# A change to a kernel

A Trainium2 kernel in raw Bass. Each change is traced through the code before it is run; then its result is given, and at the end why.

## The inputs

From the reference program:

~~~python
D_MODEL = 1024
BATCH = 1
SEQ = 1024
DEPTH = 1
DEC_BATCH = 1
DEC_SEQ = 64
PAST_LEN = 1024
CHUNK = 64
HEAD_DIM = 64
N_HEADS = (D_MODEL // 2) // HEAD_DIM
ATT_DIM = N_HEADS * HEAD_DIM
CONV_DIM = D_MODEL // 2
CONV_W = 3
MIX_DIM = ATT_DIM + CONV_DIM
IN_DIM = 4 * ATT_DIM + N_HEADS + 4 * CONV_DIM
SPLIT_POINTS = (ATT_DIM, 2 * ATT_DIM, 3 * ATT_DIM, 4 * ATT_DIM, 4 * ATT_DIM + N_HEADS,
                4 * ATT_DIM + N_HEADS + CONV_DIM, 4 * ATT_DIM + N_HEADS + 2 * CONV_DIM,
                4 * ATT_DIM + N_HEADS + 3 * CONV_DIM)
Q_BLOCK = 128
ATTN_SCALE = HEAD_DIM ** -0.5
EPS = 1e-6
NEG = -1e30
kernel_name = "fox_shortconv_parallel_hybrid_step"
_drawn_inputs = setup_inputs
def setup_inputs(seed: int = 0) -> dict:
    key = jax.random.key(seed)
    ks = jax.random.split(key, 16)
    f32 = jnp.float32
    x_prompt = jax.random.normal(ks[0], (BATCH, SEQ, D_MODEL), f32)
    x_sample = jax.random.normal(ks[1], (DEC_BATCH, DEC_SEQ, D_MODEL), f32)
    cache_k = jax.random.normal(ks[2], (DEPTH, DEC_BATCH, PAST_LEN, N_HEADS, HEAD_DIM), f32)
    cache_v = jax.random.normal(ks[3], (DEPTH, DEC_BATCH, PAST_LEN, N_HEADS, HEAD_DIM), f32)
    cache_logf = jax.nn.log_sigmoid(3.0 + jax.random.normal(ks[4], (DEPTH, DEC_BATCH, PAST_LEN, N_HEADS), f32))
    state_conv = 0.5 * jax.random.normal(ks[5], (DEPTH, DEC_BATCH, CONV_W - 1, CONV_DIM), f32)
    norm_g = 1.0 + 0.01 * jax.random.normal(ks[6], (DEPTH, D_MODEL), f32)
    w_in = jax.random.normal(ks[7], (DEPTH, D_MODEL, IN_DIM), f32) * D_MODEL ** -0.5
    b_f = jax.random.uniform(ks[8], (DEPTH, N_HEADS), f32, minval=1.0, maxval=6.0)
    q_norm_g = 1.0 + 0.01 * jax.random.normal(ks[9], (DEPTH, HEAD_DIM), f32)
    k_norm_g = 1.0 + 0.01 * jax.random.normal(ks[10], (DEPTH, HEAD_DIM), f32)
    conv_w = jax.random.normal(ks[11], (DEPTH, CONV_W, CONV_DIM), f32) * CONV_W ** -0.5
    att_out_g = 1.0 + 0.01 * jax.random.normal(ks[12], (DEPTH, ATT_DIM), f32)
    conv_out_g = 1.0 + 0.01 * jax.random.normal(ks[13], (DEPTH, CONV_DIM), f32)
    w_out = jax.random.normal(ks[14], (DEPTH, MIX_DIM, D_MODEL), f32) * (0.5 * MIX_DIM ** -0.5)
    return {"x_prompt": x_prompt, "x_sample": x_sample, "cache_k": cache_k, "cache_v": cache_v,
            "cache_logf": cache_logf, "state_conv": state_conv, "norm_g": norm_g, "w_in": w_in,
            "b_f": b_f, "q_norm_g": q_norm_g, "k_norm_g": k_norm_g, "conv_w": conv_w,
            "att_out_g": att_out_g, "conv_out_g": conv_out_g, "w_out": w_out}
def setup_inputs(seed=0):
    import zlib
    import numpy as np
    out = dict(_drawn_inputs(seed))
    spreads = {}
    factors = {'cache_logf': 27.115,
     'state_conv': 9.285,
     'norm_g': 3.817,
     'q_norm_g': 8.0,
     'k_norm_g': 5.107,
     'att_out_g': 64.0,
     'conv_out_g': 64.0}
    for name, (base, spread) in spreads.items():
        noise = np.random.default_rng([zlib.crc32(name.encode()), seed]).standard_normal(out[name].shape)
        drawn = base * np.exp(spread * noise) if base else spread * noise
        out[name] = __import__('jax').numpy.asarray(drawn.astype(out[name].dtype))
    for name, factor in factors.items():
        out[name] = (out[name] * factor).astype(out[name].dtype)
    return out
~~~

## The kernel

This version passes the check below. Parts that the changes do not touch are left out, as marked.

~~~python
from contextlib import ExitStack
import concourse.bass as bass
from concourse import mybir
ALU = mybir.AluOpType
ACT = mybir.ActivationFunctionType
AX = mybir.AxisListType.X
F32 = mybir.dt.float32
F32R = mybir.dt.float32r
BF16 = mybir.dt.bfloat16
P = 128
DM = 1024
KD = DM // P
NH = 8
HD = 64
AD = NH * HD
CD = 512
CJ = CD // P
SEQ = 1024
NS = 64
PAST = 1024
TOK = SEQ + NS
NT = 9
PB = SEQ // P
NB = 2 * PB + 1
NEW = PB
EPS = 1e-6
CUTS = [(0, 384), (384, 384), (768, 320)]
COL_F = 4 * AD
COL_B, COL_C, COL_H, COL_G = (COL_F + NH + i * CD for i in range(4))
def rows(i):
    return P if i < PB else NS
def build(nc, x_prompt, x_sample, cache_k, cache_v, cache_logf, state_conv, norm_g, w_in, b_f,
# ... lines 33 to 36 left out
    with ctx:
        at = [16512]
        def keep(name, shape, dt):
            size = 2 if dt == BF16 else 4
            for n in shape[1:]:
                size *= n
            t = nc.alloc_sbuf_tensor_at(name, shape, dt, offset=at[0])
            at[0] += (size + 31) // 32 * 32
            return t
        ident = keep("ident", [P, P], F32)
# ... lines 47 to 76 left out
        before = keep("before", [P, NB, NH], F32)
# ... lines 78 to 85 left out
        den = keep("den", [P, 2, NT], F32)
        rden = keep("rden", [P, 2, NT], F32)
        qn = keep("qn", [P, NT, AD], F32)
# ... lines 89 to 93 left out
        def place(first):
            spot = [first]
            def put(name, shape, dt):
                size = 4
                for n in shape[1:]:
                    size *= n
                t = nc.alloc_sbuf_tensor_at(name, shape, dt, offset=spot[0])
                spot[0] += (size + 31) // 32 * 32
                assert spot[0] <= 229368, (name, spot[0])
                return t
            return put, spot
        put, spot = place(early)
# ... lines 106 to 112 left out
        put, spot = place(stage)
# ... lines 114 to 120 left out
        put, spot = place(w_lo_at - half)
        u_cv = put("u_cv", [P, TOK + 4], F32)
        assert spot[0] <= w_lo_at
        put, spot = place(w_lo_at + half)
        y_cv = put("y_cv", [P, TOK + 2], F32)
        assert spot[0] <= w_lo_at + 2 * half
        put, spot = place(w_lo_at + 3 * half)
# ... lines 128 to 131 left out
        put, spot = place(spot[0])
        z_ss = put("z_ss", [P, TOK], F32)
        x_res, y_part, y_out, mix_f, a_sq = kn[:, 0:2, :], kn[:, 2, :], kn[:, 3:5, :], kn[:, 5:7, :], kn[:, 7, :]
        put, spot = place(stage)
        k_raw = put("k_raw", [P, PB, HD], F32)
        v_raw = put("v_raw", [P, NB, HD], F32)
        k_sp = put("k_sp", [P, NB, 3, HD], F32R)
        q_sp = put("q_sp", [P, NT, 4, HD], F32R)
        v_sp = put("v_sp", [P, NB, 2 * HD], F32R)
        kqT = put("kqT", [P, 2, 2 * (NB + NT), P], F32R)
        prob = put("prob", [P, 2, TOK], F32)
        pT_hi = [put(f"pT_hi{i}", [P, n * 256], F32R) for i, n in enumerate((6, 8))]
        pT_lo = [put(f"pT_lo{i}", [P, n * 256], F32R) for i, n in enumerate((6, 8))]
        o_sum = put("o_sum", [HD, 256], F32)
        ps = ctx.enter_context(nc.psum_tensor("ps", [P, 8, 512], F32))
        ps_r = ps[:, :, :].bitcast(F32R)
        bank_kq = ps[:, 6, :].rearrange("p (b n) -> p b n", n=P)
        all_scores = ps[:, 0:4, :].rearrange("p b n -> p (b n)")
        STEPS = NT * NH
        CHUNKS = 5
        GROUPS = 13
        T_GROUPS = [[list(range(b, min(b + 4, i + 1))) for b in range(0, i + 1, 4)] for i in range(PB)] + [
            [list(range(8)), [8]]]
        T_BEFORE = [sum(len(g) for g in T_GROUPS[:i]) for i in range(NT)]
        T_HEAD = sum(len(g) for g in T_GROUPS)
        assert T_HEAD % 2 == 0 and 4 * GROUPS == 2 * (NB + NT)
        def item_shape(i):
            return (P, (i + 1) * P) if i < PB else (NS, PAST + NS)
        def scores(i):
            return all_scores[:, (i % 2) * 1024:] if i < PB else all_scores
        def t_src(i, g):
            n = T_BEFORE[i] + g
            nb = len(T_GROUPS[i][g])
            if i < PB:
                return ps[:, 4 + n % 2, 0:nb * P].rearrange("p (b q) -> p b q", q=P)
            return ps[:, 4 + n % 2, :] if g == 0 else ps[0:NS, 4 + n % 2, 0:NS]
        def t_dst(pair, i, g):
            t, b = pair[(i // 2) % 2], T_GROUPS[i][g]
            if i < PB:
                q0 = (i % 2) * P
                return t[:, :].rearrange("p (b q) -> p b q", q=256)[:, b[0]:b[-1] + 1, q0:q0 + P]
            return t[:, 0:8 * NS] if g == 0 else t[0:NS, 8 * NS:9 * NS]
        def takes_at(s):
            h, i = divmod(s, NT)
            if i == 0:
                return [(h - 1, 4)] if h else []
            return [(h, i // 2 - 1)] if i % 2 == 0 and s < STEPS else []
        def puts_at(s):
            h, i = divmod(s, NT)
            if i == 0:
                return [(h - 1, 3)] if h else []
            return [(h, i // 2 - 1)] if i % 2 and i > 1 and s < STEPS else []
        def kq_at(i):
            return [g for g in (2 * i - 2, 2 * i - 1) if 0 <= g < GROUPS]
        sems = {}
        def sem(name):
            if name not in sems:
                sems[name] = ctx.enter_context(nc.semaphore(name))
            return sems[name]
        s_const, s_first, s_wfl, s_ga, s_vpad, s_lastu2 = (sem(n) for n in "s_const s_first s_wfl s_ga s_vpad s_lastu2".split())
# ... lines 192 to 212 left out
        UN = len(units)
        def unit_w(t, u):
            return t[:, (u % 2) * 1024:(u % 2 + 1) * 1024].rearrange("p (k n) -> p k n", k=KD)
# ... lines 216 to 218 left out
        s_uC, s_uH, s_uB, s_uG, s_uA = (sem(n) for n in "s_uC s_uH s_uB s_uG s_uA".split())
        s_fT, s_fsb, s_fn, s_lf, s_lfst, s_cum, s_negc, s_clf = (sem(n) for n in "s_fT s_fsb s_fn s_lf s_lfst s_cum s_negc s_clf".split())
        s_zv, s_zsq, s_zss, s_zsum, s_zg, s_lastu, s_cst = (sem(n) for n in "s_zv s_zsq s_zss s_zsum s_zg s_lastu s_cst".split())
        s_kr, s_vr = sem("s_kr"), sem("s_vr")
        s_khi, s_klo, s_vhi, s_vlo, s_ccol = (sem(n) for n in "s_khi s_klo s_vhi s_vlo s_ccol".split())
        s_pt, s_evA, s_evV = sem("s_pt"), sem("s_evA"), sem("s_evV")
        s_S, s_max, s_exp, s_T, s_Thi, s_Tlo = (sem(n) for n in "s_S s_max s_exp s_T s_Thi s_Tlo".split())
        s_O, s_Ocp, s_Osum, s_Ot, s_att, s_rden = (sem(n) for n in "s_O s_Ocp s_Osum s_Ot s_att s_rden".split())
        s_hd = sem("s_hd")
        s_pad = sem("s_pad")
        s_mT, s_mf, s_mhi, s_mlo = (sem(n) for n in "s_mT s_mf s_mhi s_mlo".split())
        s_zhi, s_zlo = sem("s_zhi"), sem("s_zlo")
# ... lines 231 to 234 left out
        WORDER = [4, 5, 6, 7, 0, 1, 2, 3]
        NCONST = 9
        @block.sync
        def _(sp):
            def load_x(i):
                if i >= 2:
                    sp.wait_ge(s_hn, i - 1)
                sp.dma_start(xt[0:rows(i), i % 2, :], x_all[i]).then_inc(s_x[i % 2], 16)
            def load_w(c, k):
                if c:
                    sp.wait_ge(s_wlo, (c - 1) * KD + k + 1)
                sp.dma_start(w_raw[:, k * 512:(k + 1) * 512], w_rows[:, k, c * 512:(c + 1) * 512]).then_inc(s_w[k], 16)
# ... lines 247 to 290 left out
            for h in range(NH):
                if h == 0:
                    sp.wait_ge(s_upe, 3 * UN)
                else:
                    sp.wait_ge(s_klo, 3 * h)
                sp.dma_start(k_raw[:, :, :], cache_k[0, 0, :, h, :].rearrange("(b p) d -> p b d", p=P)).then_inc(s_kr, 16)
                if h:
                    sp.wait_ge(s_vlo, h)
                sp.dma_start(v_raw[:, 0:PB, :], v_prompt[0, 0, :, h, :].rearrange("(b p) d -> p b d", p=P)).then_inc(s_vr, 16)
                sp.dma_start(v_raw[0:NS, NEW, :], v_sample[0, 0, :, h, :]).then_inc(s_vr, 16)
                sp.dma_start(v_raw[:, NEW + 1:NB, :], cache_v[0, 0, :, h, :].rearrange("(b p) d -> p b d", p=P)).then_inc(s_vr, 16)
            def load_wo(n, k):
                b = WORDER[k]
                if n:
                    sp.wait_ge(s_wlo4, k + 1)
                elif k == 0:
                    sp.wait_ge(s_att, CHUNKS * NH)
                sp.dma_start(w_raw[:, k * 512:(k + 1) * 512], wo_rows[:, b, n * 512:(n + 1) * 512]).then_inc(s_wo[k], 16)
            def load_res(e):
                n, i = divmod(e, NT)
                if e >= 2:
                    sp.wait_ge(s_y1, e - 1)
                sp.dma_start(x_res[0:rows(i), e % 2, :], x_all[i][:, n * 512:(n + 1) * 512]).then_inc(s_xr[e % 2], 16)
            def store_y(e):
                n, i = divmod(e, NT)
                sp.wait_ge(s_y2, e + 1)
                sp.dma_start(y_dst[i][:, n * 512:(n + 1) * 512], y_out[0:rows(i), e % 2, :]).then_inc(s_yst[e % 2], 16)
# ... lines 318 to 334 left out
        def _(act):
            def square_x(i):
                r = rows(i)
                act.wait_ge(s_x[i % 2], 16 * (i // 2 + 1))
                act.activation(ps[0:r, 4:6, :].rearrange("p b n -> p (b n)"), xt[0:r, i % 2, :], ACT.Square,
                               accum_out=x_ss[0:r, i:i + 1]).then_inc(s_xsq, 1)
                act.wait_ge(s_xsq, i + 1)
                act.activation(x_rms[0:r, i:i + 1], x_ss[0:r, i:i + 1], ACT.Sqrt, scale=1.0 / DM,
                               bias=eps_c[0:r, :]).then_inc(s_xrms, 1)
            def w_high(c, k):
                act.wait_ge(s_w[k], 16 * (c + 1))
                if c:
                    if k < KD - 1:
                        act.wait_ge(s_wused, (c - 1) * (KD - 1) + k + 1)
                    else:
                        act.wait_ge(s_pn, c * NT)
                act.copy(w_hi[:, k * 512:(k + 1) * 512], w_raw[:, k * 512:(k + 1) * 512]).then_inc(s_whi, 1)
            def h_high(i):
                r = rows(i)
                act.wait_ge(s_hT, i + 1)
                act.copy(h_hi[:, :, i * P:i * P + r],
                         ps[:, 2 * (i % 2):2 * (i % 2) + 2, :].rearrange("p b (k t) -> p (b k) t", t=P)[:, :, 0:r]
                         ).then_inc(s_hhi, 1)
# ... lines 358 to 370 left out
            def root(e):
                r = rows(e % NT)
                act.wait_ge(s_ss, e + 1)
                act.activation(qk_rms[0:r, e, :], qk_ss[0:r, e, :], ACT.Sqrt, scale=1.0 / HD,
                               bias=eps_c[0:r, :]).then_inc(s_rt, 1)
# ... lines 376 to 404 left out
            def unit_high(u):
                act.wait_ge(s_uw[u % 2], 16 * (u // 2 + 1))
                act.wait_ge(s_pn, 3 * NT)
                if u >= 2:
                    act.wait_ge(s_upe, 3 * (u - 1))
                act.copy(unit_w(w_hi, u), unit_w(w_raw, u)).then_inc(s_uhi, 1)
# ... lines 411 to 451 left out
            def split_high(h):
                if h:
                    act.wait_ge(s_pt, GROUPS * h)
                else:
                    act.wait_ge(s_upe, 3 * UN)
                    act.wait_ge(s_zg, CJ)
                cols = slice(h * HD, (h + 1) * HD)
                act.copy(k_sp[:, 0:NT, 1, :], kn[:, :, cols]).then_inc(s_khi, 1)
                act.copy(q_sp[:, :, 0:2, :], qn[:, :, cols].unsqueeze(2).to_broadcast([P, NT, 2, HD])).then_inc(s_khi, 1)
                act.wait_ge(s_kr, 16 * (h + 1))
                act.copy(k_sp[:, NT:NB, 1, :], k_raw[:, :, :]).then_inc(s_khi, 1)
            def v_high(h):
                if h:
                    act.wait_ge(s_O, CHUNKS * h)
                act.wait_ge(s_vr, 48 * (h + 1))
                if h == 0:
                    act.wait_ge(s_vpad, 1)
                act.copy(v_sp[:, :, 0:HD], v_raw[:, :, :]).then_inc(s_vhi, 1)
            def spread(h, g):
                if g % 2 == 0:
                    act.wait_ge(s_pt, GROUPS * h + g + 1)
                    if g == 0 and h >= 2:
                        act.wait_ge(s_S, NT * (h - 1))
                    act.copy(kqT[:, h % 2, 4 * g:4 * g + 4, :], bank_kq).then_inc(s_evA, 1)
            def soft(h, i):
                act.wait_ge(s_max, NT * h + i + 1)
                if h or i >= 2:
                    act.wait_ge(s_T, T_HEAD * h + (T_BEFORE[i - 1] if i >= 2 else 0))
                r, nk = item_shape(i)
                act.activation(prob[0:r, i % 2, 0:nk], scores(i)[0:r, 0:nk], ACT.Exp,
                               bias=neg_max[0:r, i % 2:i % 2 + 1], accum_out=den[0:r, h % 2, i:i + 1]).then_inc(s_exp, 1)
            def t_part(h, i):
                c = i // 2
                for g in range(len(T_GROUPS[i])):
                    act.wait_ge(s_T, T_HEAD * h + T_BEFORE[i] + g + 1)
                    if i % 2 == 0 and g == 0 and c >= 2:
                        act.wait_ge(s_O, CHUNKS * h + c - 1)
                    elif i == 0 and g == 0 and h:
                        act.wait_ge(s_O, CHUNKS * h)
                    act.copy(t_dst(pT_hi, i, g), t_src(i, g)).then_inc(s_Thi, 1)
            def o_take(h, c):
                act.wait_ge(s_O, CHUNKS * h + c + 1)
                if c == 4:
                    act.wait_ge(s_rden, CHUNKS * h + 5)
                    act.wait_ge(s_Ot, 4 * (h + 1))
                    act.activation(o_sum[:, 0:HD], ps[0:NS, 7, 0:HD], ACT.Copy,
                                   scale=rden[0:NS, h % 2, PB:NT]).then_inc(s_Ocp, 1)
                else:
                    if h or c:
                        act.wait_ge(s_att, CHUNKS * h + c)
                    act.copy(o_sum[:, :], ps[0:HD, 7, 0:256]).then_inc(s_Ocp, 1)
            split_high(0)
            for g in range(GROUPS):
                spread(0, g)
            v_high(0)
            soft(0, 0)
            for s in range(STEPS + 1):
                h, i = divmod(s, NT)
                if s + 1 < STEPS:
                    soft(*divmod(s + 1, NT))
                if s < STEPS:
                    t_part(h, i)
                for c_h, c in takes_at(s):
                    o_take(c_h, c)
                if s < STEPS and i == 0 and h + 1 < NH:
                    split_high(h + 1)
                if s < STEPS and h + 1 < NH:
                    for g in kq_at(i):
                        spread(h + 1, g)
                if s < STEPS and i == 0 and h:
                    v_high(h)
            act.wait_ge(s_att, CHUNKS * NH)
            def z_high(i):
                r = rows(i)
                act.copy(h_hi[:, CJ:KD, i * P:i * P + r], zg[:, :, i * P:i * P + r]).then_inc(s_zhi, 1)
            def wo_high(n, k):
                act.wait_ge(s_wo[k], 16 * (n + 1))
                if n and k < KD - 1:
                    act.wait_ge(s_wo_used, k + 1)
                elif n:
                    act.wait_ge(s_y, NT)
                act.copy(w_hi[:, k * 512:(k + 1) * 512], w_raw[:, k * 512:(k + 1) * 512]).then_inc(s_whi4, 1)
            def mix_high(i):
                r = rows(i)
                act.wait_ge(s_mf, i + 1)
                act.copy(h_hi[:, 0:CJ, i * P:i * P + r],
                         mix_f[:, i % 2, :].rearrange("p (j t) -> p j t", j=CJ)[:, :, 0:r]).then_inc(s_mhi, 1)
# ... lines 539 to 556 left out
        def _(pool):
# ... lines 558 to 572 left out
            def split_low(h):
                cols = slice(h * HD, (h + 1) * HD)
                pool.wait_ge(s_khi, 3 * h + 1)
                pool.tensor_tensor(k_sp[:, 0:NT, 0, :], kn[:, :, cols], k_sp[:, 0:NT, 1, :].bitcast(F32), ALU.subtract).then_inc(s_klo, 1)
                pool.wait_ge(s_khi, 3 * h + 2)
                pool.tensor_tensor(q_sp[:, :, 2, :], qn[:, :, cols], q_sp[:, :, 0, :].bitcast(F32), ALU.subtract).then_inc(s_klo, 1)
                pool.wait_ge(s_khi, 3 * h + 3)
                pool.tensor_tensor(k_sp[:, NT:NB, 0, :], k_raw[:, :, :], k_sp[:, NT:NB, 1, :].bitcast(F32), ALU.subtract).then_inc(s_klo, 1)
            def v_low(h):
                pool.wait_ge(s_vhi, h + 1)
                pool.tensor_tensor(v_sp[:, :, HD:2 * HD], v_raw[:, :, :], v_sp[:, :, 0:HD].bitcast(F32), ALU.subtract).then_inc(s_vlo, 1)
            split_low(0)
            v_low(0)
            for h in range(1, NH):
                split_low(h)
                v_low(h)
            for n in range(2):
                for k in range(KD):
                    b = slice(k * 512, (k + 1) * 512)
                    pool.wait_ge(s_whi4, n * KD + k + 1)
                    pool.tensor_tensor(w_lo[:, b], w_raw[:, b], w_hi[:, b].bitcast(F32), ALU.subtract).then_inc(s_wlo4, 1)
        @block.vector
        def _(dve):
            done = [0]
            def link(ins):
                done[0] += 1
                ins.then_inc(s_dv, 1)
                dve.wait_ge(s_dv, done[0])
# ... lines 601 to 605 left out
            def normalise(i):
                r = rows(i)
                dve.wait_ge(s_xrms, i + 1)
                link(dve.reciprocal(x_inv[0:r, i:i + 1], x_rms[0:r, i:i + 1]))
                if i >= 2:
                    dve.wait_ge(s_hT, i - 1)
                dve.scalar_tensor_tensor(out=hn[0:r, i % 2, :], in0=xt[0:r, i % 2, :], scalar=x_inv[0:r, i:i + 1],
                                         in1=g_x[0:r, :], op0=ALU.mult, op1=ALU.mult).then_inc(s_hn, 1)
            def h_low(i):
                r = rows(i)
                dve.wait_ge(s_hhi, i + 1)
                cols = slice(i * P, i * P + r)
                dve.tensor_tensor(h_lo[:, :, cols],
                                  ps[:, 2 * (i % 2):2 * (i % 2) + 2, :].rearrange("p b (k t) -> p (b k) t", t=P)[:, :, 0:r],
                                  h_hi[:, :, cols].bitcast(F32), ALU.subtract).then_inc(s_hlo, 1)
            def sums(e):
                r = rows(e % NT)
                dve.wait_ge(s_ev, e + 1)
                dve.tensor_reduce(qk_ss[0:r, e, :], sq[0:r, e % 2, :].rearrange("p (h d) -> p h d", h=NH), AX,
                                  ALU.add).then_inc(s_ss, 1)
            def norm(e):
                c, i = divmod(e, NT)
                r = rows(i)
                t, g = (qn, g_q) if c == 0 else (kn, g_k)
                v = t[0:r, i, :].rearrange("p (h d) -> p h d", h=NH)
                dve.wait_ge(s_rt, e + 1)
                link(dve.reciprocal(qk_inv[0:r, e, :], qk_rms[0:r, e, :]))
                if c == 0:
                    link(dve.tensor_scalar(qk_inv[0:r, e, :], qk_inv[0:r, e, :], HD ** -0.5, None, ALU.mult))
                link(dve.tensor_tensor(v, v, qk_inv[0:r, e, :].unsqueeze(2).to_broadcast([r, NH, HD]), ALU.mult))
                dve.tensor_tensor(v, v, g[0:r, :].unsqueeze(1).to_broadcast([r, NH, HD]), ALU.mult).then_inc(s_norm, 1)
# ... lines 637 to 691 left out
            for u, (kind, j, _) in enumerate(units):
                bank = 3 * (u % 2)
                if kind == "h":
# ... lines 695 to 710 left out
                    W = TOK + 2
# ... lines 712 to 743 left out
            dve.reciprocal(z_inv[:, 0:PB], z_rms[:, 0:PB]).then_inc(s_inv, 1)
            dve.reciprocal(z_inv[0:NS, PB:NT], z_rms[0:NS, PB:NT]).then_inc(s_inv, 1)
            def c_cols(h):
                if h:
                    dve.wait_ge(s_pt, GROUPS * h)
                else:
                    dve.memset(v_raw[NS:P, NEW, :], 0.0).then_inc(s_vpad, 1)
                    dve.wait_ge(s_pad, 3)
                    dve.wait_ge(s_negc, 1)
                dve.tensor_copy(k_sp[:, :, 2, 0:2], neg_c2[:, :, h, :].bitcast(F32)).then_inc(s_ccol, 1)
            def spread(h, g):
                if g % 2:
                    dve.wait_ge(s_pt, GROUPS * h + g + 1)
                    if g == 1 and h >= 2:
                        dve.wait_ge(s_S, NT * (h - 1))
                    dve.tensor_copy(kqT[:, h % 2, 4 * g:4 * g + 4, :], bank_kq).then_inc(s_evV, 1)
            def top(h, i):
                dve.wait_ge(s_S, NT * h + i + 1)
                if h or i >= 2:
                    dve.wait_ge(s_exp, NT * h + (i - 1 if i >= 2 else 0))
                r, nk = item_shape(i)
                dve.tensor_reduce(neg_max[0:r, i % 2:i % 2 + 1], scores(i)[0:r, 0:nk], AX, ALU.max, negate=True).then_inc(s_max, 1)
            def t_part(h, i):
                c = i // 2
                for g in range(len(T_GROUPS[i])):
                    dve.wait_ge(s_Thi, T_HEAD * h + T_BEFORE[i] + g + 1)
                    dve.tensor_tensor(t_dst(pT_lo, i, g), t_src(i, g), t_dst(pT_hi, i, g).bitcast(F32),
                                      ALU.subtract).then_inc(s_Tlo, 1)
            def o_take(h, c):
                if c == 4:
                    dve.wait_ge(s_exp, NT * (h + 1))
                    dve.reciprocal(rden[0:NS, h % 2, PB:NT], den[0:NS, h % 2, PB:NT]).then_inc(s_rden, 1)
                    dve.wait_ge(s_rden, CHUNKS * h + 5)
                    dve.wait_ge(s_Ocp, CHUNKS * h + 5)
                    dve.scalar_tensor_tensor(out=qn[0:NS, PB, h * HD:(h + 1) * HD], in0=ps[0:NS, 7, HD:2 * HD],
                                             scalar=rden[0:NS, h % 2, PB:NT], in1=o_sum[:, 0:HD],
                                             op0=ALU.mult, op1=ALU.add).then_inc(s_att, 1)
                    return
                dve.wait_ge(s_exp, NT * h + 2 * c + 2)
                dve.reciprocal(rden[:, h % 2, 2 * c:2 * c + 2], den[:, h % 2, 2 * c:2 * c + 2]).then_inc(s_rden, 1)
                dve.wait_ge(s_Ocp, CHUNKS * h + c + 1)
                dve.tensor_tensor(o_sum[:, :], ps[HD:P, 7, 0:256], o_sum[:, :], ALU.add).then_inc(s_Osum, 1)
            def o_put(h, c):
                dve.wait_ge(s_Ot, 4 * h + c + 1)
                dve.wait_ge(s_rden, CHUNKS * h + c + 1)
                dve.tensor_tensor(qn[:, 2 * c:2 * c + 2, h * HD:(h + 1) * HD],
                                  ps[:, 7, 256:384].rearrange("p (i d) -> p i d", i=2),
                                  rden[:, h % 2, 2 * c:2 * c + 2].unsqueeze(2).to_broadcast([P, 2, HD]),
                                  ALU.mult).then_inc(s_att, 1)
            c_cols(0)
            for g in range(GROUPS):
                spread(0, g)
            top(0, 0)
            for s in range(STEPS + 1):
                h, i = divmod(s, NT)
                if s + 1 < STEPS:
                    top(*divmod(s + 1, NT))
                for c_h, c in puts_at(s):
                    o_put(c_h, c)
                if s < STEPS:
                    t_part(h, i)
                for c_h, c in takes_at(s):
                    o_take(c_h, c)
                if s < STEPS and i == 0 and h + 1 < NH:
                    c_cols(h + 1)
                if s < STEPS and h + 1 < NH:
                    for g in kq_at(i):
                        spread(h + 1, g)
            def z_low(i):
                cols = slice(i * P, i * P + rows(i))
                dve.wait_ge(s_zhi, i + 1)
                dve.tensor_tensor(h_lo[:, CJ:KD, cols], zg[:, :, cols], h_hi[:, CJ:KD, cols].bitcast(F32), ALU.subtract).then_inc(s_zlo, 1)
            def mix(i):
                r = rows(i)
                cols = slice(i * P, i * P + r)
                m = mix_f[:, i % 2, :].rearrange("p (j t) -> p j t", j=CJ)[:, :, 0:r]
                dve.wait_ge(s_mT, i + 1)
                dve.tensor_tensor(m, ps[:, i % 2, :].rearrange("p (j t) -> p j t", j=CJ)[:, :, 0:r], silu_a[:, :, cols],
                                  ALU.mult).then_inc(s_mf, 1)
            def mix_low(i):
                r = rows(i)
                cols = slice(i * P, i * P + r)
                m = mix_f[:, i % 2, :].rearrange("p (j t) -> p j t", j=CJ)[:, :, 0:r]
                dve.wait_ge(s_mhi, i + 1)
                dve.tensor_tensor(h_lo[:, 0:CJ, cols], m, h_hi[:, 0:CJ, cols].bitcast(F32), ALU.subtract).then_inc(s_mlo, 1)
# ... lines 829 to 858 left out
        def _(pe):
            def three(out, a_hi, a_lo, b_hi, b_lo, first, last):
                pe.matmul(out, a_hi, b_hi, start=first, stop=False)
                pe.matmul(out, a_hi, b_lo, start=False, stop=False)
                return pe.matmul(out, a_lo, b_hi, start=False, stop=last)
            def turn_x(i):
                r = rows(i)
                pe.wait_ge(s_hn, i + 1)
                if i >= 2:
                    pe.wait_ge(s_hlo, i - 1)
                for k in range(KD):
                    t = pe.transpose(ps[:, 2 * (i % 2) + k // 4, (k % 4) * P:(k % 4) * P + r],
                                     hn[0:r, i % 2, k * P:(k + 1) * P], ident[0:r, 0:r])
                t.then_inc(s_hT, 1)
# ... lines 873 to 908 left out
            def cumulate():
                pe.wait_ge(s_lf, 1)
                pe.wait_ge(s_clf, 16)
                pe.matmul(ps[:, 6, 0:NB * NH], upto_f[:, :], lf[:, :, :], start=True, stop=True).then_inc(s_cum, 1)
                pe.matmul(ps[:, 6, NB * NH:2 * NB * NH], ones_f[:, :], lf[:, :, :], start=True, stop=True).then_inc(s_cum, 1)
# ... lines 914 to 943 left out
            def kq_group(h, g):
                if g == 0:
                    pe.wait_ge(s_klo, 3 * (h + 1))
                    pe.wait_ge(s_ccol, h + 1)
                    if h:
                        pe.wait_ge(s_evA, 7 * h)
                elif g % 2:
                    pe.wait_ge(s_evA, 7 * h + (g + 1) // 2)
                else:
                    pe.wait_ge(s_evV, 6 * h + g // 2)
                for n in range(4):
                    b, part = divmod(4 * g + n, 2)
                    if b < NB:
                        src = k_sp[:, b, part:part + 2, :]
                    else:
                        src = q_sp[:, b - NB, 2 * part:2 * part + 2, :]
                    t = pe.transpose(ps_r[:, 6, n * P:(n + 1) * P], src.rearrange("p s d -> p (s d)"), ident_r[:, :])
                t.then_inc(s_pt, 1)
            def score(h, i):
                if i == 0:
                    pe.wait_ge(s_evA, 7 * (h + 1))
                    pe.wait_ge(s_evV, 6 * (h + 1))
                if h and i < 2:
                    pe.wait_ge(s_exp, NT * h)
                elif i >= 2:
                    pe.wait_ge(s_exp, NT * h + (i if i == 8 else i - 1))
                m = rows(i)
                out = scores(i)
                if i < PB:
                    pieces = [(b, min(b + 4, i + 1), b * P) for b in range(0, i + 1, 4)]
                else:
                    pieces = [(NT, NT + 4, 0), (NT + 4, NB, 512), (NEW, NEW + 1, PAST)]
                par = kqT[:, h % 2].rearrange("p (b s) n -> p b s n", s=2)
                for b0, b1, col in pieces:
                    width = P if b0 != NEW or i < PB else NS
                    own = b1 == i + 1 if i < PB else b0 == NEW
                    n = (b1 - b0) * width
                    for part in range(2):
                        ins = pe.matmul(out[0:m, col:col + n], par[:, NB + i, part, 0:m], par[:, b0:b1, part, 0:width],
                                        start=part == 0, stop=part == 1 and not own)
                    if own:
                        ins = pe.matmul(out[0:m, col + n - width:col + n], ident_b[0:m, 0:m], future_b[0:m, 0:width],
                                        start=False, stop=True)
                ins.then_inc(s_S, 1)
            def turn_p(h, i):
                pe.wait_ge(s_exp, NT * h + i + 1)
                m = rows(i)
                for g, blocks in enumerate(T_GROUPS[i]):
                    n = T_BEFORE[i] + g
                    if h or n >= 2:
                        pe.wait_ge(s_Tlo, T_HEAD * h + n - 1)
                    for b in blocks:
                        w = P if b < 8 else NS
                        t = pe.transpose(ps[0:w, 4 + n % 2, (b - blocks[0]) * m:(b - blocks[0] + 1) * m],
                                         prob[0:m, i % 2, b * P:b * P + w], ident[0:m, 0:m])
                    t.then_inc(s_T, 1)
            def weigh(h, c):
                if c == 0:
                    pe.wait_ge(s_vlo, h + 1)
                if h or c:
                    pe.wait_ge(s_att, CHUNKS * h + c)
                pe.wait_ge(s_Tlo, T_HEAD * h + (T_BEFORE[2 * c + 2] if c < 4 else T_HEAD))
                hi, lo = pT_hi[c % 2], pT_lo[c % 2]
                if c < 4:
                    for b in range(2 * c + 2):
                        q0 = 0 if b <= 2 * c else P
                        cols = slice(b * 256 + q0, (b + 1) * 256)
                        pe.matmul(ps[:, 7, q0:256], v_sp[:, b, :], hi[:, cols], start=b == 0, stop=False, skip_group_check=True)
                        ins = pe.matmul(ps[0:HD, 7, q0:256], v_sp[:, b, 0:HD], lo[:, cols], start=False,
                                        stop=b == 2 * c + 1, skip_group_check=True)
                else:
                    for n in range(9):
                        k = P if n < 8 else NS
                        b = NT + n if n < 8 else NEW
                        cols = slice(n * NS, (n + 1) * NS)
                        pe.matmul(ps[0:NS, 7, 0:P], hi[0:k, cols], v_sp[0:k, b, :], start=n == 0, stop=False, skip_group_check=True)
                        ins = pe.matmul(ps[0:NS, 7, 0:HD], lo[0:k, cols], v_sp[0:k, b, 0:HD], start=False, stop=n == 8,
                                        skip_group_check=True)
                ins.then_inc(s_O, 1)
            def o_turn(h, c):
                pe.wait_ge(s_Osum, 4 * h + c + 1)
                for n in range(2):
                    t = pe.transpose(ps[:, 7, 256 + n * HD:256 + (n + 1) * HD], o_sum[:, n * P:(n + 1) * P], ident[0:HD, 0:HD])
                t.then_inc(s_Ot, 1)
            for g in range(GROUPS):
                kq_group(0, g)
            score(0, 0)
            for s in range(STEPS + 1):
                h, i = divmod(s, NT)
                if s + 1 < STEPS:
                    score(*divmod(s + 1, NT))
                for c_h, c in puts_at(s):
                    o_turn(c_h, c)
                if s < STEPS:
                    turn_p(h, i)
                for c_h, c in takes_at(s):
                    weigh(c_h, c)
                if s < STEPS and h + 1 < NH:
                    for g in kq_at(i):
                        kq_group(h + 1, g)
            def turn_mix(i):
                r = rows(i)
                if i == 0:
                    pe.wait_ge(s_att, CHUNKS * NH)
                if i >= 2:
                    pe.wait_ge(s_mf, i - 1)
                for j in range(CJ):
                    t = pe.transpose(ps[:, i % 2, j * P:j * P + r], qn[0:r, i, j * P:(j + 1) * P], ident[0:r, 0:r])
                t.then_inc(s_mT, 1)
# ... lines 1053 to 1077 left out
_OUTS = [("y_prompt", (1, SEQ, DM)), ("y_sample", (1, NS, DM)), ("k_prompt", (1, 1, SEQ, NH, HD)),
         ("v_prompt", (1, 1, SEQ, NH, HD)), ("logf_prompt", (1, 1, SEQ, NH)), ("k_sample", (1, 1, NS, NH, HD)),
         ("v_sample", (1, 1, NS, NH, HD)), ("logf_sample", (1, 1, NS, NH)), ("conv_last", (P, CJ, 4))]
def kernel(**inputs):
# ... lines 1082 to 1084 left out
    def by_channel(a):
        return np.ascontiguousarray(a.reshape(-1, CJ, P).transpose(2, 1, 0))
# ... lines 1087 to 1097 left out
    for n, v in a.items():
        v = np.ascontiguousarray(v)
        arrays[f"in_{n}"] = v
        args[n] = nc.dram_tensor(f"in_{n}", v.shape, F32, kind="ExternalInput").ap()
    for n, shape in _OUTS:
        args[n] = nc.dram_tensor(f"out_{n}", shape, F32, kind="ExternalOutput").ap()
# ... lines 1104 to 1110 left out
~~~

## The check

Each version is built for the chip and then run in the instruction-level simulator with its race detector on. The run must end, and the outputs must be finite and agree with the reference within bounds. A version can fail by a data race, a semaphore race, a deadlock, NaN or inf, wrong values, a read of memory that it has not written, or a refusal by the build. The simulator fills memory that was never written with NaN and refuses most reads of bytes that still belong to an earlier tile.

## Change 1, to the kernel above

~~~diff
--- before.py
+++ after.py
@@ -134,14 +134,12 @@
         x_res, y_part, y_out, mix_f, a_sq = kn[:, 0:2, :], kn[:, 2, :], kn[:, 3:5, :], kn[:, 5:7, :], kn[:, 7, :]
         put, spot = place(stage)
         k_raw = put("k_raw", [P, PB, HD], F32)
-        v_raw = put("v_raw", [P, NB, HD], F32)
+        v_raw = put("v_raw", [P, 2, NB, HD], F32)
         k_sp = put("k_sp", [P, NB, 3, HD], F32R)
         q_sp = put("q_sp", [P, NT, 4, HD], F32R)
-        v_sp = put("v_sp", [P, NB, 2 * HD], F32R)
         kqT = put("kqT", [P, 2, 2 * (NB + NT), P], F32R)
         prob = put("prob", [P, 2, TOK], F32)
-        pT_hi = [put(f"pT_hi{i}", [P, n * 256], F32R) for i, n in enumerate((6, 8))]
-        pT_lo = [put(f"pT_lo{i}", [P, n * 256], F32R) for i, n in enumerate((6, 8))]
+        pT = put("pT", [P, 2, 8 * 256], F32)
         o_sum = put("o_sum", [HD, 256], F32)
         ps = ctx.enter_context(nc.psum_tensor("ps", [P, 8, 512], F32))
         ps_r = ps[:, :, :].bitcast(F32R)
@@ -165,11 +163,11 @@
             if i < PB:
                 return ps[:, 4 + n % 2, 0:nb * P].rearrange("p (b q) -> p b q", q=P)
             return ps[:, 4 + n % 2, :] if g == 0 else ps[0:NS, 4 + n % 2, 0:NS]
-        def t_dst(pair, i, g):
-            t, b = pair[(i // 2) % 2], T_GROUPS[i][g]
+        def t_dst(i, g):
+            t, b = pT[:, (i // 2) % 2, :], T_GROUPS[i][g]
             if i < PB:
                 q0 = (i % 2) * P
-                return t[:, :].rearrange("p (b q) -> p b q", q=256)[:, b[0]:b[-1] + 1, q0:q0 + P]
+                return t.rearrange("p (b q) -> p b q", q=256)[:, b[0]:b[-1] + 1, q0:q0 + P]
             return t[:, 0:8 * NS] if g == 0 else t[0:NS, 8 * NS:9 * NS]
         def takes_at(s):
             h, i = divmod(s, NT)
@@ -180,7 +178,9 @@
             h, i = divmod(s, NT)
             if i == 0:
                 return [(h - 1, 3)] if h else []
-            return [(h, i // 2 - 1)] if i % 2 and i > 1 and s < STEPS else []
+            if s >= STEPS:
+                return []
+            return [(h, i // 2 - 1)] if i % 2 and i > 1 else [(h - 1, 4)] if i == 1 and h else []
         def kq_at(i):
             return [g for g in (2 * i - 2, 2 * i - 1) if 0 <= g < GROUPS]
         sems = {}
@@ -219,12 +219,11 @@
         s_uC, s_uH, s_uB, s_uG, s_uA = (sem(n) for n in "s_uC s_uH s_uB s_uG s_uA".split())
         s_fT, s_fsb, s_fn, s_lf, s_lfst, s_cum, s_negc, s_clf = (sem(n) for n in "s_fT s_fsb s_fn s_lf s_lfst s_cum s_negc s_clf".split())
         s_zv, s_zsq, s_zss, s_zsum, s_zg, s_lastu, s_cst = (sem(n) for n in "s_zv s_zsq s_zss s_zsum s_zg s_lastu s_cst".split())
-        s_kr, s_vr = sem("s_kr"), sem("s_vr")
-        s_khi, s_klo, s_vhi, s_vlo, s_ccol = (sem(n) for n in "s_khi s_klo s_vhi s_vlo s_ccol".split())
+        s_kr, s_vr = sem("s_kr"), [sem("s_vr0"), sem("s_vr1")]
+        s_khi, s_klo, s_ccol = (sem(n) for n in "s_khi s_klo s_ccol".split())
         s_pt, s_evA, s_evV = sem("s_pt"), sem("s_evA"), sem("s_evV")
-        s_S, s_max, s_exp, s_T, s_Thi, s_Tlo = (sem(n) for n in "s_S s_max s_exp s_T s_Thi s_Tlo".split())
-        s_O, s_Ocp, s_Osum, s_Ot, s_att, s_rden = (sem(n) for n in "s_O s_Ocp s_Osum s_Ot s_att s_rden".split())
-        s_hd = sem("s_hd")
+        s_S, s_max, s_exp, s_T, s_Tcp = (sem(n) for n in "s_S s_max s_exp s_T s_Tcp".split())
+        s_O, s_Ocp, s_Ot, s_att, s_rden = (sem(n) for n in "s_O s_Ocp s_Ot s_att s_rden".split())
         s_pad = sem("s_pad")
         s_mT, s_mf, s_mhi, s_mlo = (sem(n) for n in "s_mT s_mf s_mhi s_mlo".split())
         s_zhi, s_zlo = sem("s_zhi"), sem("s_zlo")
@@ -294,11 +293,12 @@
                 else:
                     sp.wait_ge(s_klo, 3 * h)
                 sp.dma_start(k_raw[:, :, :], cache_k[0, 0, :, h, :].rearrange("(b p) d -> p b d", p=P)).then_inc(s_kr, 16)
-                if h:
-                    sp.wait_ge(s_vlo, h)
-                sp.dma_start(v_raw[:, 0:PB, :], v_prompt[0, 0, :, h, :].rearrange("(b p) d -> p b d", p=P)).then_inc(s_vr, 16)
-                sp.dma_start(v_raw[0:NS, NEW, :], v_sample[0, 0, :, h, :]).then_inc(s_vr, 16)
-                sp.dma_start(v_raw[:, NEW + 1:NB, :], cache_v[0, 0, :, h, :].rearrange("(b p) d -> p b d", p=P)).then_inc(s_vr, 16)
+                if h >= 2:
+                    sp.wait_ge(s_O, CHUNKS * (h - 1))
+                v = v_raw[:, h % 2]
+                sp.dma_start(v[:, 0:PB, :], v_prompt[0, 0, :, h, :].rearrange("(b p) d -> p b d", p=P)).then_inc(s_vr[h % 2], 16)
+                sp.dma_start(v[0:NS, NEW, :], v_sample[0, 0, :, h, :]).then_inc(s_vr[h % 2], 16)
+                sp.dma_start(v[:, NEW + 1:NB, :], cache_v[0, 0, :, h, :].rearrange("(b p) d -> p b d", p=P)).then_inc(s_vr[h % 2], 16)
             def load_wo(n, k):
                 b = WORDER[k]
                 if n:
@@ -460,13 +460,6 @@
                 act.copy(q_sp[:, :, 0:2, :], qn[:, :, cols].unsqueeze(2).to_broadcast([P, NT, 2, HD])).then_inc(s_khi, 1)
                 act.wait_ge(s_kr, 16 * (h + 1))
                 act.copy(k_sp[:, NT:NB, 1, :], k_raw[:, :, :]).then_inc(s_khi, 1)
-            def v_high(h):
-                if h:
-                    act.wait_ge(s_O, CHUNKS * h)
-                act.wait_ge(s_vr, 48 * (h + 1))
-                if h == 0:
-                    act.wait_ge(s_vpad, 1)
-                act.copy(v_sp[:, :, 0:HD], v_raw[:, :, :]).then_inc(s_vhi, 1)
             def spread(h, g):
                 if g % 2 == 0:
                     act.wait_ge(s_pt, GROUPS * h + g + 1)
@@ -480,46 +473,27 @@
                 r, nk = item_shape(i)
                 act.activation(prob[0:r, i % 2, 0:nk], scores(i)[0:r, 0:nk], ACT.Exp,
                                bias=neg_max[0:r, i % 2:i % 2 + 1], accum_out=den[0:r, h % 2, i:i + 1]).then_inc(s_exp, 1)
-            def t_part(h, i):
-                c = i // 2
-                for g in range(len(T_GROUPS[i])):
-                    act.wait_ge(s_T, T_HEAD * h + T_BEFORE[i] + g + 1)
-                    if i % 2 == 0 and g == 0 and c >= 2:
-                        act.wait_ge(s_O, CHUNKS * h + c - 1)
-                    elif i == 0 and g == 0 and h:
-                        act.wait_ge(s_O, CHUNKS * h)
-                    act.copy(t_dst(pT_hi, i, g), t_src(i, g)).then_inc(s_Thi, 1)
             def o_take(h, c):
+                w = 2 * P if c < 4 else NS
                 act.wait_ge(s_O, CHUNKS * h + c + 1)
-                if c == 4:
-                    act.wait_ge(s_rden, CHUNKS * h + 5)
-                    act.wait_ge(s_Ot, 4 * (h + 1))
-                    act.activation(o_sum[:, 0:HD], ps[0:NS, 7, 0:HD], ACT.Copy,
-                                   scale=rden[0:NS, h % 2, PB:NT]).then_inc(s_Ocp, 1)
-                else:
-                    if h or c:
-                        act.wait_ge(s_att, CHUNKS * h + c)
-                    act.copy(o_sum[:, :], ps[0:HD, 7, 0:256]).then_inc(s_Ocp, 1)
+                if h or c:
+                    act.wait_ge(s_Ot, CHUNKS * h + c)
+                act.copy(o_sum[:, 0:w], ps[0:HD, 7, 0:w]).then_inc(s_Ocp, 1)
             split_high(0)
             for g in range(GROUPS):
                 spread(0, g)
-            v_high(0)
             soft(0, 0)
             for s in range(STEPS + 1):
                 h, i = divmod(s, NT)
+                if s < STEPS and h + 1 < NH:
+                    for g in kq_at(i):
+                        spread(h + 1, g)
                 if s + 1 < STEPS:
                     soft(*divmod(s + 1, NT))
-                if s < STEPS:
-                    t_part(h, i)
                 for c_h, c in takes_at(s):
                     o_take(c_h, c)
                 if s < STEPS and i == 0 and h + 1 < NH:
                     split_high(h + 1)
-                if s < STEPS and h + 1 < NH:
-                    for g in kq_at(i):
-                        spread(h + 1, g)
-                if s < STEPS and i == 0 and h:
-                    v_high(h)
             act.wait_ge(s_att, CHUNKS * NH)
             def z_high(i):
                 r = rows(i)
@@ -578,14 +552,8 @@
                 pool.tensor_tensor(q_sp[:, :, 2, :], qn[:, :, cols], q_sp[:, :, 0, :].bitcast(F32), ALU.subtract).then_inc(s_klo, 1)
                 pool.wait_ge(s_khi, 3 * h + 3)
                 pool.tensor_tensor(k_sp[:, NT:NB, 0, :], k_raw[:, :, :], k_sp[:, NT:NB, 1, :].bitcast(F32), ALU.subtract).then_inc(s_klo, 1)
-            def v_low(h):
-                pool.wait_ge(s_vhi, h + 1)
-                pool.tensor_tensor(v_sp[:, :, HD:2 * HD], v_raw[:, :, :], v_sp[:, :, 0:HD].bitcast(F32), ALU.subtract).then_inc(s_vlo, 1)
-            split_low(0)
-            v_low(0)
-            for h in range(1, NH):
+            for h in range(NH):
                 split_low(h)
-                v_low(h)
             for n in range(2):
                 for k in range(KD):
                     b = slice(k * 512, (k + 1) * 512)
@@ -747,7 +715,6 @@
                 if h:
                     dve.wait_ge(s_pt, GROUPS * h)
                 else:
-                    dve.memset(v_raw[NS:P, NEW, :], 0.0).then_inc(s_vpad, 1)
                     dve.wait_ge(s_pad, 3)
                     dve.wait_ge(s_negc, 1)
                 dve.tensor_copy(k_sp[:, :, 2, 0:2], neg_c2[:, :, h, :].bitcast(F32)).then_inc(s_ccol, 1)
@@ -766,49 +733,40 @@
             def t_part(h, i):
                 c = i // 2
                 for g in range(len(T_GROUPS[i])):
-                    dve.wait_ge(s_Thi, T_HEAD * h + T_BEFORE[i] + g + 1)
-                    dve.tensor_tensor(t_dst(pT_lo, i, g), t_src(i, g), t_dst(pT_hi, i, g).bitcast(F32),
-                                      ALU.subtract).then_inc(s_Tlo, 1)
-            def o_take(h, c):
-                if c == 4:
-                    dve.wait_ge(s_exp, NT * (h + 1))
-                    dve.reciprocal(rden[0:NS, h % 2, PB:NT], den[0:NS, h % 2, PB:NT]).then_inc(s_rden, 1)
-                    dve.wait_ge(s_rden, CHUNKS * h + 5)
-                    dve.wait_ge(s_Ocp, CHUNKS * h + 5)
-                    dve.scalar_tensor_tensor(out=qn[0:NS, PB, h * HD:(h + 1) * HD], in0=ps[0:NS, 7, HD:2 * HD],
-                                             scalar=rden[0:NS, h % 2, PB:NT], in1=o_sum[:, 0:HD],
-                                             op0=ALU.mult, op1=ALU.add).then_inc(s_att, 1)
-                    return
-                dve.wait_ge(s_exp, NT * h + 2 * c + 2)
-                dve.reciprocal(rden[:, h % 2, 2 * c:2 * c + 2], den[:, h % 2, 2 * c:2 * c + 2]).then_inc(s_rden, 1)
-                dve.wait_ge(s_Ocp, CHUNKS * h + c + 1)
-                dve.tensor_tensor(o_sum[:, :], ps[HD:P, 7, 0:256], o_sum[:, :], ALU.add).then_inc(s_Osum, 1)
+                    dve.wait_ge(s_T, T_HEAD * h + T_BEFORE[i] + g + 1)
+                    if i % 2 == 0 and g == 0 and c >= 2:
+                        dve.wait_ge(s_O, CHUNKS * h + c - 1)
+                    elif i == 0 and g == 0 and h:
+                        dve.wait_ge(s_O, CHUNKS * h)
+                    dve.tensor_copy(t_dst(i, g), t_src(i, g)).then_inc(s_Tcp, 1)
             def o_put(h, c):
-                dve.wait_ge(s_Ot, 4 * h + c + 1)
+                i0, i1 = (2 * c, 2 * c + 2) if c < 4 else (PB, NT)
+                m, n = rows(i0), i1 - i0
+                r = rden[0:m, h % 2, i0:i1]
+                dve.wait_ge(s_exp, NT * h + i1)
+                dve.reciprocal(r, den[0:m, h % 2, i0:i1]).then_inc(s_rden, 1)
                 dve.wait_ge(s_rden, CHUNKS * h + c + 1)
-                dve.tensor_tensor(qn[:, 2 * c:2 * c + 2, h * HD:(h + 1) * HD],
-                                  ps[:, 7, 256:384].rearrange("p (i d) -> p i d", i=2),
-                                  rden[:, h % 2, 2 * c:2 * c + 2].unsqueeze(2).to_broadcast([P, 2, HD]),
-                                  ALU.mult).then_inc(s_att, 1)
+                dve.wait_ge(s_Ot, CHUNKS * h + c + 1)
+                dve.tensor_tensor(qn[0:m, i0:i1, h * HD:(h + 1) * HD],
+                                  ps[0:m, 7, 256:256 + n * HD].rearrange("p (i d) -> p i d", i=n),
+                                  r.unsqueeze(2).to_broadcast([m, n, HD]), ALU.mult).then_inc(s_att, 1)
             c_cols(0)
             for g in range(GROUPS):
                 spread(0, g)
             top(0, 0)
             for s in range(STEPS + 1):
                 h, i = divmod(s, NT)
+                for g in kq_at(i - 1) if s < STEPS and h + 1 < NH and i else ():
+                    spread(h + 1, g)
                 if s + 1 < STEPS:
                     top(*divmod(s + 1, NT))
                 for c_h, c in puts_at(s):
                     o_put(c_h, c)
                 if s < STEPS:
                     t_part(h, i)
-                for c_h, c in takes_at(s):
-                    o_take(c_h, c)
                 if s < STEPS and i == 0 and h + 1 < NH:
                     c_cols(h + 1)
-                if s < STEPS and h + 1 < NH:
-                    for g in kq_at(i):
-                        spread(h + 1, g)
+            o_put(NH - 1, 4)
             def z_low(i):
                 cols = slice(i * P, i * P + rows(i))
                 dve.wait_ge(s_zhi, i + 1)
@@ -991,7 +949,7 @@
                 for g, blocks in enumerate(T_GROUPS[i]):
                     n = T_BEFORE[i] + g
                     if h or n >= 2:
-                        pe.wait_ge(s_Tlo, T_HEAD * h + n - 1)
+                        pe.wait_ge(s_Tcp, T_HEAD * h + n - 1)
                     for b in blocks:
                         w = P if b < 8 else NS
                         t = pe.transpose(ps[0:w, 4 + n % 2, (b - blocks[0]) * m:(b - blocks[0] + 1) * m],
@@ -999,48 +957,50 @@
                     t.then_inc(s_T, 1)
             def weigh(h, c):
                 if c == 0:
-                    pe.wait_ge(s_vlo, h + 1)
+                    pe.wait_ge(s_vr[h % 2], 48 * (h // 2 + 1))
                 if h or c:
-                    pe.wait_ge(s_att, CHUNKS * h + c)
-                pe.wait_ge(s_Tlo, T_HEAD * h + (T_BEFORE[2 * c + 2] if c < 4 else T_HEAD))
-                hi, lo = pT_hi[c % 2], pT_lo[c % 2]
+                    pe.wait_ge(s_Ocp, CHUNKS * h + c)
+                pe.wait_ge(s_Tcp, T_HEAD * h + (T_BEFORE[2 * c + 2] if c < 4 else T_HEAD))
+                t, v = pT[:, c % 2, :], v_raw[:, h % 2]
                 if c < 4:
                     for b in range(2 * c + 2):
                         q0 = 0 if b <= 2 * c else P
-                        cols = slice(b * 256 + q0, (b + 1) * 256)
-                        pe.matmul(ps[:, 7, q0:256], v_sp[:, b, :], hi[:, cols], start=b == 0, stop=False, skip_group_check=True)
-                        ins = pe.matmul(ps[0:HD, 7, q0:256], v_sp[:, b, 0:HD], lo[:, cols], start=False,
+                        ins = pe.matmul(ps[0:HD, 7, q0:256], v[:, b, :], t[:, b * 256 + q0:(b + 1) * 256], start=b == 0,
                                         stop=b == 2 * c + 1, skip_group_check=True)
                 else:
                     for n in range(9):
                         k = P if n < 8 else NS
                         b = NT + n if n < 8 else NEW
-                        cols = slice(n * NS, (n + 1) * NS)
-                        pe.matmul(ps[0:NS, 7, 0:P], hi[0:k, cols], v_sp[0:k, b, :], start=n == 0, stop=False, skip_group_check=True)
-                        ins = pe.matmul(ps[0:NS, 7, 0:HD], lo[0:k, cols], v_sp[0:k, b, 0:HD], start=False, stop=n == 8,
-                                        skip_group_check=True)
+                        ins = pe.matmul(ps[0:HD, 7, 0:NS], v[0:k, b, :], t[0:k, n * NS:(n + 1) * NS], start=n == 0,
+                                        stop=n == 8, skip_group_check=True)
                 ins.then_inc(s_O, 1)
             def o_turn(h, c):
-                pe.wait_ge(s_Osum, 4 * h + c + 1)
-                for n in range(2):
-                    t = pe.transpose(ps[:, 7, 256 + n * HD:256 + (n + 1) * HD], o_sum[:, n * P:(n + 1) * P], ident[0:HD, 0:HD])
+                pe.wait_ge(s_Ocp, CHUNKS * h + c + 1)
+                if h or c:
+                    pe.wait_ge(s_att, CHUNKS * h + c)
+                for n in range(2 if c < 4 else 1):
+                    m = P if c < 4 else NS
+                    t = pe.transpose(ps[0:m, 7, 256 + n * HD:256 + (n + 1) * HD], o_sum[:, n * P:n * P + m], ident[0:HD, 0:HD])
                 t.then_inc(s_Ot, 1)
             for g in range(GROUPS):
                 kq_group(0, g)
             score(0, 0)
             for s in range(STEPS + 1):
                 h, i = divmod(s, NT)
+                ahead = kq_at(i) if s < STEPS and h + 1 < NH else []
                 if s + 1 < STEPS:
                     score(*divmod(s + 1, NT))
+                for g in ahead[0:1]:
+                    kq_group(h + 1, g)
                 for c_h, c in puts_at(s):
                     o_turn(c_h, c)
                 if s < STEPS:
                     turn_p(h, i)
                 for c_h, c in takes_at(s):
                     weigh(c_h, c)
-                if s < STEPS and h + 1 < NH:
-                    for g in kq_at(i):
-                        kq_group(h + 1, g)
+                for g in ahead[1:]:
+                    kq_group(h + 1, g)
+            o_turn(NH - 1, 4)
             def turn_mix(i):
                 r = rows(i)
                 if i == 0:
~~~

### Trace

1. The diff in order.
- Buffers: `v_raw` becomes `[P, 2, NB, HD]`. `v_sp`, `pT_hi` and `pT_lo` go, and one F32 `pT` `[P, 2, 2048]` comes. `t_dst` loses its pair argument.
- `puts_at`: adds `(h-1, 4)` at i=1.
- Semaphores: `s_vr` becomes two. `s_vhi`, `s_vlo`, `s_Thi`, `s_Tlo`, `s_Osum` and `s_hd` go; `s_Tcp` comes.
- Sync: V loads go to slot `h % 2`, waiting on `s_O`.
- ACT: `v_high` and `t_part` go. `o_take` becomes one copy of bank 7. `spread` moves ahead of `soft`.
- Pool: `v_low` goes.
- DVE: the pad memset and `o_take` go. `t_part` copies banks 4/5 to `pT`. `o_put` handles all five chunks from bank 7. `spread` moves one step later.
- PE: `turn_p` waits on `s_Tcp`. `weigh` uses F32 operands and waits on `s_Ocp` instead of `s_att`. `o_turn` waits on `s_Ocp` and `s_att`. The kq groups are split around the step, and a final `o_turn(NH - 1, 4)` is added.

2. Space. `v_raw` grows by 17·64·4 = 4352 bytes. `v_sp` frees 17·128·4 = 8704. The pT pairs took 2·(6+8)·1024 = 28672 and `pT` takes 16384. The total shrinks. The shifted `k_sp` and `q_sp` have pads counted by `s_pad`, whose writers are left out, so their timing cannot be judged here.

3. V slots. Head h loads into slot h%2 after `sp.wait_ge(s_O, CHUNKS * (h - 1))` for h≥2. For h=2 this is 5, the whole of head 0, the last reader of slot 0. `weigh(2,0)` waits for `s_vr[0]` ≥ 96, which is six DMAs of 16. For h=7, `s_vr[1]` ≥ 48·4 = 192, four heads of that parity. A later same-parity load cannot fill an earlier count, because it is held by `s_O`. Slot 1's first load follows `s_klo` ≥ 3, hence `split_high(0)` with its `s_upe` and `s_zg` waits, so it is no earlier than the old `k_sp` write there. Closed.

4. Is the unset half of block NEW read now that the memset is gone? Chunks 0 to 3 read b = 0 to 7. Chunk 4 reads b = 9 to 16 in full and NEW with `k = NS`, rows 0:64, which the `v_sample` DMA writes. Closed.

5. Operands. `v[:, b, :]` is [128, 64] and `t` is [128, 256] or [128, 128], both F32. The output `ps[0:HD, 7, q0:256]` has 64 partitions and stays in one bank. b=0 starts over columns 0:256; b=2c+1 adds columns 128:256. Earlier chunks leave no live partial. Chunk 4 gives [64, 64]; its transpose reads `o_sum[:, 0:64]` into `ps[0:64, 7, 256:320]`. Legal shapes. A transpose clears bank bits, but PE issues none inside a `weigh` group.

6. `pT` reuse. Slot 0 is written at i=0 after `s_O` ≥ 5h, covering `weigh(h-1,4)`. At i=4, c=2, the wait is 5h+1, covering `weigh(h,0)`. At i=8 it is 5h+3, covering `weigh(h,2)`. Slot 1 at i=2 follows the DVE wait for 5h at i=0, which includes `weigh(h-1,3)`. Closed.

7. Deadlock through the moved spreads? At head h, step i=3, PE does score(4), kq group 4, `o_turn(h,0)`, `turn_p(3)`, then kq group 5.
- Group 4 needs `s_evV` 6(h+1)+2, from DVE `spread(3)` at the head of its step 3; that needs group 3, at the end of PE step 2.
- ACT `spread(4)` before `soft(4)` needs only group 4.
- Group 5 needs that ACT spread.
- At i=1, group 0 needs `split_high(h+1)` and `c_cols(h+1)` from step 0; DVE's step 0 needs `s_O` 5h, from `weigh(h-1,4)`, after `turn_p(h,0)`, which needs `s_Tcp` only T_HEAD·h−1.
- At i=7, group 12 is evicted by ACT, and DVE takes group 11. `score(h+1,0)` then finds both counts.

No cycle. The final step 72 runs chunk 3's turn, `weigh(7,4)` and ACT's copy, then `o_turn(7,4)` and `o_put(7,4)`. It closes too.

8. `o_sum` and the turn columns. `o_take(h,c)` waits `s_Ot` 5h+c before overwriting `o_sum`. `o_turn(h,c)` waits `s_att` 5h+c before overwriting columns 256:384. Both match the running counts, since puts run 0, 1, 2, 3, 4 per head. The bytes are safe. `rden` waits its own reciprocal's count. Closed.

9. Bank 7 as a bank. `weigh` writes columns 0:256 while DVE `o_put` reads 256:384 of the same bank, partitions from 0. Does something still order them now that `weigh` no longer waits for `s_att`?
- `weigh(h,1)` at i=4 waits `s_Tcp` ≥ T_HEAD·h+T_BEFORE[4]. DVE issued `o_put(h,0)` at step 3 before `t_part(h,3)`, and its queue is strict FIFO, so that count follows the read. Chunks 2 and 3 have the same shape.
- `weigh(h,0)` at i=2 waits for `t_part(h,1)`, which follows `o_put(h-1,4)`. Covered.

10. The remaining chunk is `weigh(h-1,4)`, at step (h,0). Take h=1. PE issues `score(1,1)`, `o_turn(0,3)`, `turn_p(1,0)`, `weigh(0,4)`.
- `weigh(0,4)` waits `s_Ocp` ≥ 4, ACT's copy of chunk 3, already needed by `o_turn(0,3)`.
- It waits `s_Tcp` ≥ T_HEAD, reached by DVE `t_part(0,8)` at step (0,8).
- DVE runs `o_put(0,3)` at step (1,0), after `top(1,1)` and after that `t_part(0,8)`.
- `turn_p(1,0)` waits `s_exp` ≥ 10 and `s_Tcp` ≥ T_HEAD−1. `soft(1,0)` depends on `top(1,0)`, also before `o_put(0,3)`.

So no count that PE waits on includes `o_put(0,3)`. The put itself waits for `s_Ot` ≥ 4, from the transposes just ahead of `turn_p(1,0)`.

11. Do they meet? After `o_turn`, PE has one transpose and then nine F32 matmuls into `ps[0:64, 7, 0:64]`. DVE, after `top(1,1)` over 256 columns and a small reciprocal, reads `ps[0:128, 7, 256:384]`. Partitions 0:64 are shared, quadrants 0 and 1. The Trainium skill's PSUM page states that two engines on one bank and quadrant collide even at disjoint columns, and asks for ordering by bank. ACT's `o_take(0,4)` read, which waits `s_O` ≥ 5 and `s_Ot` ≥ 4, is not ordered behind the put either. At step 72 the gap is barer: `weigh(7,4)` follows `o_turn(7,3)` directly. The removed `pe.wait_ge(s_att, CHUNKS * h + c)` with c=4 demanded exactly this put.

12. Weighing. Counts, V slots, `pT` reuse and values close, and no cycle appears. The fault is the missing order at chunk 4: a PE write of bank 7 against DVE's read of bank 7, first possible at the head 0 to head 1 boundary and repeated every head. The bytes are disjoint, so values would stay right if only overlapping bytes were compared; that is the main way to a pass. The forecast is a PSUM bank conflict reported as a data race.

Verdict before the run: it fails with a data race (chance of passing: 30 in 100).

### Result

The version failed with a data race.

~~~text
PsumBankConflict: PSUM bank conflict (core 0): DVE READ(ps) and the earlier PE WRITE(ps) both use PSUM bank 7, partitions 0-31, and nothing orders them: the earlier instruction is PE instruction #2483 and engine DVE is only synchronized with PE instructions through #2474.
Prior Instruction I-5752 :  PE Matmult out=[dt.float32@ps_set+3584:[[4096, 64], [1, 64]]] in=[dt.float32@pT_118_set+448:[[4096, 128], [1, 64]], dt.float32@v_raw_113_set+1024:[[2176, 128], [1, 64]]] start_tensor_calc=False stop_tensor_calc=False tile_size=(128, 64) tile_position=(0, 0) 
Current Instruction I-2183 : DVE TensorTensor wait:S[s_Ot]>=4 out=[dt.float32@qn_91_set+3072:[[4608, 128], [512, 2], [1, 64]]] in=[dt.float32@ps_set+3840:[[4096, 128], [1, 128]], dt.float32@rden_90_set+6:[[18, 128], [1, 2], [0, 64]]] op=AluOpType.mult  update:S[s_att]++1
~~~

## Trying a fix

Step 11 found this: DVE's `s_Ot` ≥ 4 read is `o_put(0,3)`, and PE #2483 is a `weigh(0,4)` matmul, both on bank 7. `weigh` must wait for `s_att` as well as `s_Ocp`; it owns the write, and chunk 4 of every head passes there.

~~~diff
--- before.py
+++ after.py
@@ -961,4 +961,5 @@
                 if h or c:
                     pe.wait_ge(s_Ocp, CHUNKS * h + c)
+                    pe.wait_ge(s_att, CHUNKS * h + c)
                 pe.wait_ge(s_Tcp, T_HEAD * h + (T_BEFORE[2 * c + 2] if c < 4 else T_HEAD))
                 t, v = pT[:, c % 2, :], v_raw[:, h % 2]
~~~

`weigh(h,4)` now waits for 5h+4, a count that includes `o_put(h,3)`. That put needs only `o_turn(h,3)` and `score`, both issued earlier in PE's same step, so no cycle arises; at step 72 the count is 39. The other chunks' puts come a DVE step earlier. The ACT copy follows through `s_O`. No space changes. What remains is a hidden fault in left-out lines or later heads, which seems unlikely. Chance of passing: 91 in 100.

The patched version passed the check.

The pass confirms that it is enough for PE to wait for the previous chunk's put before every chunk after the first. The patch cures the fault and gives up the overlap of chunk 4's matmuls with that put; the patched version was not run on a chip. By step 9's argument a wait under `c == 4` would also do; that version was not run. The forecast's "needs only" is false: `o_put` also has `dve.wait_ge(s_exp, NT * h + i1)` and follows `top`, which adds no cycle.

## Why change 1 failed

Between two engines, ordering on PSUM goes by bank and quadrant, not by bytes: the message shows it, and the Trainium skill's PSUM page agrees. Before the change, `weigh` waited for `pe.wait_ge(s_att, CHUNKS * h + c)`, which counts the put's read.

The same page says that an overlap on a chip raises `PSUM_COLLISION` and mostly corrupts the read, so a chip can give wrong values whenever the two coincide (not run).

The trace in hindsight. Steps 10 and 11 decided it and hold: they name chunk 4's write against chunk 3's put at the head 0 to head 1 boundary.

Step 2 left the timing of the `s_pad` writers open because their lines are left out. The patched version's pass settles that for the simulator, and also the values and step 7's "No cycle".

It does not test step 9 by itself, because the added wait holds every chunk after the first, not chunk 4 alone.

Step 11's second pair, ACT's `o_take(0,4)` read beside the put, is ordered in the patched version: `s_O` ≥ 5 now follows `s_att` ≥ 4. The `s_Ocp` wait in `weigh` is redundant, since `o_turn` of the chunk before has already waited on PE for the same count; the put too follows the ACT copy through `o_turn` and `s_Ot`.

To carry over. When a change swaps the semaphore that guards a PSUM bank, list every engine that still reads or writes any column of that bank in the same quadrants and check each loop position, since neighbouring iterations may be ordered only by an unrelated wait that the last chunk lacks.
